# A change to a kernel

A Trainium2 kernel in raw Bass. Each change is traced through the code before it is run; then its result is given, and at the end why.

## The inputs

From the reference program:

~~~python
D_MODEL = 1024
BATCH = 1
SEQ = 512
DEPTH = 1
CHUNK = 64
Q_BLOCK = 128
NORM_EPS = 1e-6
MLA_HEADS = 8
MLA_Q_RANK = 384
MLA_KV_RANK = 256
MLA_NOPE = 64
MLA_ROPE = 32
MLA_QK_DIM = MLA_NOPE + MLA_ROPE
MLA_V = 64
ROPE_THETA = 10000.0
FOX_HEADS = 8
FOX_HEAD_DIM = 64
FOX_WIDTH = FOX_HEADS * FOX_HEAD_DIM
SSM_HEADS = 16
SSM_HEAD_DIM = 64
SSM_INNER = SSM_HEADS * SSM_HEAD_DIM
SSM_GROUPS = 2
SSM_STATE = 128
SSM_CONV = 4
SSM_XBC = SSM_INNER + 2 * SSM_GROUPS * SSM_STATE
D_FF = 2816
FFN_CONV = 3
N_BRANCH = 3
MLA_OUT = MLA_HEADS * MLA_V
MLA_IN = MLA_Q_RANK + MLA_KV_RANK + MLA_ROPE
FOX_IN = 3 * FOX_WIDTH + FOX_HEADS
SSM_IN = SSM_INNER + SSM_XBC + SSM_HEADS
GATE_IN = N_BRANCH * D_MODEL
D_IN = MLA_IN + FOX_IN + SSM_IN + GATE_IN
PLE_DIM = 256
BRANCH_WIDTH = D_MODEL // 2
N_BRANCH_2 = 4
SG_BLOCK = 128
SG_GROUPS = 4
SG_WIDTH = BRANCH_WIDTH
GLA_HEADS = 4
GLA_DK = 64
GLA_DV = BRANCH_WIDTH // GLA_HEADS
GLA_RANK = 16
GLA_TAU = 16.0
ATT_HEADS = 8
ATT_BAND = 9
def setup_inputs(seed=0):
    out = dict(first_inputs(seed))
    for name, value in second_inputs(seed + 1).items():
        if name != "x":
            out[name + "_2"] = value
    return out
def setup_inputs(seed=0):
    import zlib
    import numpy as np
    out = dict(_drawn_inputs(seed))
    spreads = {}
    factors = {'norm_mix_g': 3.041,
     'b_gate': 8.0,
     'mla_q_norm_g': 8.0,
     'mla_kv_norm_g': 8.0,
     'mla_q_gain': 8.0,
     'mla_k_gain': 8.0,
     'fox_q_gain': 8.0,
     'fox_k_gain': 8.0,
     'ssm_conv_b': 22.78,
     'ssm_D': 180.979,
     'ssm_norm_g': 20.242,
     'norm_ffn_g': 3.566,
     'ffn_conv_b': 7.219,
     'sg_ln_g_2': 42.073,
     'sg_ln_b_2': 172.765,
     'gla_b_a_2': 5.881,
     'gla_norm_g_2': 37.459,
     'conv_dw_b_2': 19.132,
     'conv_ln_g_2': 145.233,
     'conv_ln_b_2': 200.0,
     'b_gate_2': 29.6,
     'norm3_g_2': 200.0,
     'b_ple_gate_2': 200.0,
     'norm1_g_2': 2.783,
     'sg_b_2': 29.363,
     'gla_w_a2_2': 3.502,
     'att_rel_bias_2': 24.466,
     'norm2_g_2': 8.0,
     'p_2': 8.0,
     'w_ple_gate_2': 8.0,
     'w_ple_2': 8.0}
    for name, (base, spread) in spreads.items():
        noise = np.random.default_rng([zlib.crc32(name.encode()), seed]).standard_normal(out[name].shape)
        drawn = base * np.exp(spread * noise) if base else spread * noise
        out[name] = __import__('jax').numpy.asarray(drawn.astype(out[name].dtype))
    for name, factor in factors.items():
        out[name] = (out[name] * factor).astype(out[name].dtype)
    return out
~~~

## The kernel

This version passes the check below. Parts that the changes do not touch are left out, as marked.

~~~python
from contextlib import ExitStack
import numpy as np
import concourse.bass as bass
from concourse import mybir
F32 = mybir.dt.float32
F32R = mybir.dt.float32r
I32 = mybir.dt.int32
ALU = mybir.AluOpType
ACT = mybir.ActivationFunctionType
AX = mybir.AxisListType.X
P = 128
# ... lines 12 to 19 stand in the diff
    KT = DM // P
    ROPE = 32
    NOPE = 64
    DQ = NOPE + ROPE
    HEADS = 8
    HD = 64
    SH = A["ssm_D"].shape[1]
    QR = A["mla_w_uq"].shape[1]
# ... lines 28 to 34 stand in the diff
    STEPS = 4 * NT
    PAIR_BANK = 7
# ... lines 37 to 42 left out
    first, second = ([(n, *x) for x in branch_order(4)] for n in range(2))
# ... lines 44 to 49 left out
    stages = STAGES if STOP is None else STAGES[:STAGES.index(STOP) + 1]
    with ExitStack() as ctx:
        def sb(name, shape, dt=F32):
            return ctx.enter_context(nc.sbuf_tensor(name, shape, dt))
        def sem(name):
            return ctx.enter_context(nc.semaphore(name))
        with ExitStack() as again:
            spare_r = again.enter_context(nc.sbuf_tensor("spare_r", [P, NT * DM], F32R))
        X = sb("X", [P, NT, DM])
# ... lines 59 to 68 left out
        AREA = 25600
        WH = sb("WH", [P, RING, SLAB], F32R)
        with ExitStack() as again:
            WL = again.enter_context(nc.sbuf_tensor("WL", [P, RING, SLAB], F32R))
        W = sb("W", [P, RING, SLAB])
        with ExitStack() as again:
            arena_r = again.enter_context(nc.sbuf_tensor("arena_r", [P, AREA], F32R))
        with ExitStack() as again:
            again.enter_context(nc.sbuf_tensor("before_slots", [P, 14336], F32))
            slots_r = again.enter_context(nc.sbuf_tensor("slots_r", [P, 8192], F32R))
# ... lines 79 to 102 left out
        ps = [ctx.enter_context(nc.psum_tensor(f"ps{i}", [P, 512], F32)) for i in range(NB)]
        def split_at(off, *shape):
            return at(off, *shape, area=arena_r)
# ... lines 106 to 131 left out
        def plain(ap):
            return ap.bitcast(F32)
        def at(off, *shape, area=None):
            n = int(np.prod(shape))
            v = (arena if area is None else area)[:, off:off + n]
            if len(shape) == 1:
                return v
            names = "abcd"[:len(shape)]
            return v.rearrange(f"p ({' '.join(names)}) -> p {' '.join(names)}",
                               **{c: s for c, s in zip(names, shape)})
        def bc(ap, shape):
            return ap.to_broadcast(shape)
        pe_done = sem("pe_done")
# ... lines 145 to 147 left out
        slab_lo = sem("slab_lo")
        slab_piece = sem("slab_piece")
        hi_ready = sem("hi_ready")
# ... lines 151 to 200 left out
        acc_ready = sem("acc_ready")
        act_ready = sem("act_ready")
        y_split = sem("y_split")
        sum_ready = sem("sum_ready")
        prod_ready = sem("prod_ready")
# ... lines 206 to 209 left out
        h_ready = sem("h_ready")
# ... lines 211 to 222 left out
        pool_zero = sem("pool_zero")
# ... lines 224 to 239 left out
        b11_in, b12_in, b21_in, b22_in = sem("b11_in"), sem("b12_in"), sem("b21_in"), sem("b22_in")
        f1_in = [sem(f"f1_in{j}") for j in range(4)]
        t1_made, t2_made, t3_made, t4_made = sem("t1_made"), sem("t2_made"), sem("t3_made"), sem("t4_made")
        part_done = sem("part_done")
        chain_read = sem("chain_read")
        squared = sem("squared")
        s1_made, s2_made, s3_made, s4_made = sem("s1_made"), sem("s2_made"), sem("s3_made"), sem("s4_made")
        form_hi = sem("form_hi")
        a_forms, b_forms, c_forms = sem("a_forms"), sem("b_forms"), sem("c_forms")
# ... lines 249 to 257 left out
        def win(c0, c1, name="w_in"):
            return A[name][0, :, c0:c1].rearrange("(k p) n -> p k n", p=P)
# ... lines 260 to 280 left out
        def band_p():
            q = at(18432, 2560)
            return by_tile(q[:, 0:256], q[:, 256:768], q[:, 768:1536], q[:, 1536:2560])
# ... lines 284 to 315 left out
        def pcol(name, k, n=1):
            return par[:, col[name] + k:col[name] + k + n]
        HOME, DONE = {}, {}
        slabs = []
        release = []
        stage_slabs = []
# ... lines 322 to 328 left out
        BIAS = 14336
        GLU, CONV = 23040, 6144
        first_params = [p for p in place if p[1] < P]
        slab_of = {}
        def use(eng, name):
            eng.wait_ge(pe_done, DONE[name])
            return ps[HOME[name][0]]
        def freed(ins, name):
            ins.then_inc(bank_free[HOME[name][0]], 1)
        def taken(eng, name):
            eng.wait_ge(bank_free[HOME[name][0]], HOME[name][1] + 1)
# ... lines 340 to 344 left out
        CHUNKS, PAIRS, FORMS = 4, 4, 7
        PARTS = [("P1", 0, "A", "b11", 0, 0), ("P5", 3, "C", "t1", 2, 1), ("P2", 1, "B", "b21", 0, 0),
                 ("P6", 4, "A", "t2", 0, 1), ("P3", 6, "C", "b22", 0, 1), ("P7", 5, "A", "t3", 2, 1),
                 ("P4", 2, "A", "t4", 2, 0)]
        PART_BANKS = {"A": 0, "B": 2, "C": 4}
        FORM_HI, FORM_LO, RAW_SLOTS, RELU, SQ = 0, 7168, 14336, 22528, 23552
        XN_OF = {4: (RAW_SLOTS, RAW_SLOTS + 4096)}
        raw_of, f2_slabs = {}, []
# ... lines 353 to 368 left out
        def part_end(c, name, t=1):
            return part_done, 14 * c + 2 * [p[0] for p in PARTS].index(name) + t + 1
# ... lines 371 to 376 stand in the diff
        @block.tensor
        def _(pe):
# ... lines 379 to 393 left out
            def slab(kt, cols, *pieces):
                i = len(slabs)
                slabs.append((kt, cols, pieces))
# ... lines 397 to 402 stand in the diff
            def product(out_, st, mv, first, last, chained=False):
                pe.matmul(out_, st[0], mv[0], start=first, stop=False, skip_group_check=chained)
                pe.matmul(out_, st[0], mv[1], start=False, stop=False, skip_group_check=chained)
                return pe.matmul(out_, st[1], mv[0], start=False, stop=last, skip_group_check=chained)
# ... lines 407 to 484 left out
            def norm(tag, n):
                norm_now[:] = [tag, n, [0, 0]]
                norm_half(0)
# ... lines 488 to 802 left out
            def pe_down(tag, name, k0, kn, need):
                full = A[name][0].rearrange("(k p) n -> p k n", p=P)
                ht = pair(0, kn)
                asked = [0]
                def src(k, t):
                    if asked[0] <= k:
                        pe.wait_ge(h_ready, need - kn + k + 1)
                        asked[0] = k + 1
# ... lines 811 to 825 stand in the diff
                        c = 2576 + 512 * i + 256 * j
                        w = slab(KT, 256, win(c, c + 256, "w_in_2"))
# ... lines 828 to 998 left out
            def pe_ple():
# ... lines 1000 to 1023 left out
                for t in range(NT):
                    b = bank(("pg", t, 1))
                    for k in range(KT):
                        if t == 0 and k == 4:
                            ws.append(slab(4, 512, full[:, 4:8, 512:1024]))
                        mm = product(b[:, :], hnt(k, t), [x[:, k % 4, :] for x in ws[k // 4]], k == 0, k == KT - 1)
                    mm.then_inc(pe_done, 1)
                slab_read()
# ... lines 1032 to 1040 stand in the diff
            for s in stages:
                program[s]()
# ... lines 1043 to 1045 left out
        def _(sp):
# ... lines 1047 to 1072 left out
            def chunk_weights(c):
# ... lines 1074 to 1088 left out
                sp.wait_ge(*part_end(c - 1, "P3"))
                second_weights(c, "b11", b11_in)
                sp.wait_ge(*part_end(c - 1, "P7"))
                second_weights(c, "b12", b12_in)
                sp.wait_ge(*part_end(c - 1, "P4"))
# ... lines 1094 to 1100 stand in the diff
                        chunk_weights(c)
# ... lines 1102 to 1105 left out
                if i == 1:
                    xr = A["x"][0].rearrange("(t p) d -> p t d", p=P)
                    for t in range(2, NT):
                        sp.dma_start(X[:, t, :], xr[:, t, :]).then_inc(x_in[t], 16)
                    for ap, start, n in first_params[1:]:
                        sp.dma_start(rows[start % P:start % P + n, start // P, 0:ap.shape[1]], ap)\
# ... lines 1112 to 1118 stand in the diff
                for ap in pieces:
                    n = ap.shape[-1]
                    sp.dma_start(dst[:, :, c:c + n], ap).then_inc(slab_in[i % RING], 16)
# ... lines 1122 to 1135 left out
        def _(pool):
            chain = [0]
            def link(ins):
                chain[0] += 1
                ins.then_inc(pool_chain, 1)
                pool.wait_ge(pool_chain, chain[0])
# ... lines 1142 to 1203 left out
            def attention(first, steps, p):
                for step in range(steps):
                    pool.wait_ge(sums_inverted, first + step + 1)
                    s = 2 * (step % STEPS) + 1
# ... lines 1208 to 1214 stand in the diff
            def pool_norm1():
                pool.wait_ge(rel_tab, 1)
                pool.dma_start(rel_dram, at(512, 640)[0:HEADS, :]).then_inc(rel_out, 16)
                pool.wait_ge(rel_out, 16)
            def pool_convin():
# ... lines 1220 to 1223 left out
                bias = at(BIAS, HEADS, 512)
                for h in range(HEADS):
# ... lines 1226 to 1232 stand in the diff
                boundary(pool, gpsimd_end, k)
        @block.scalar
        def _(act):
# ... lines 1236 to 1238 left out
            def split(upto):
                while made[0] < min(upto + 1, len(slabs)):
# ... lines 1241 to 1247 stand in the diff
                        if what < 4:
                            act.wait_ge(f1_in[what], 16 * c)
                        else:
                            arrived(c, PARTS[what - 4][3])
                    else:
# ... lines 1253 to 1258 stand in the diff
                else:
                    act.wait_ge({"t1": t1_made, "t2": t2_made, "t3": t3_made, "t4": t4_made}[source], c + 1)
# ... lines 1261 to 1271 left out
            def result(name):
                split(slab_of[name] + 1)
                return use(act, name)
            def link(ins):
                chain[0] += 1
                ins.then_inc(act_chain, 1)
                act.wait_ge(act_chain, chain[0])
# ... lines 1279 to 1293 left out
            def act_norm(n, gain, tag=None):
# ... lines 1295 to 1300 stand in the diff
                    cols = slice(half * S // 2, (half + 1) * S // 2)
# ... lines 1302 to 1305 left out
                if tag is None:
# ... lines 1307 to 1318 left out
                        square(t, n)
# ... lines 1320 to 1326 stand in the diff
                    if t == NT - 1:
# ... lines 1328 to 1336 stand in the diff
                for now in range(steps + LAG):
                    if now < steps:
                        tag, j, pair, t = step_of(tags, now)
# ... lines 1340 to 1465 left out
                def silu(c):
                    act.wait_ge(acc_ready, c + 1)
                    dst = acc[:, c % 3, :] if c < 8 else BC[:, c - 8, :]
                    act.activation(dst, acc[:, c % 3, :], ACT.Silu).then_inc(act_ready, 1)
# ... lines 1470 to 1561 left out
                        rows_high("G2", n)
                    gate_out("G2", n, kind, cc, j)
# ... lines 1564 to 1592 stand in the diff
                    for c in range(4):
                        b = result((name, c))
                        src = backwards(b[:, :]) if name == "aq" else in_tiles(b[:, :])
# ... lines 1596 to 1714 left out
                def high(i, first, n):
                    src = raw[:, 1 + first:1 + first + n, :].rearrange("p a b -> p (a b)")
                    act.activation(form(i, first, n, "hi"), src, ACT.Copy).then_inc(form_hi, 1)
# ... lines 1718 to 1741 left out
            def act_ple():
# ... lines 1743 to 1763 left out
                for t in range(NT):
# ... lines 1765 to 1773 left out
                    act.activation(stat2[:, t:t + 1], stat2[:, t:t + 1], ACT.Sqrt, bias=stat[:, t:t + 1],
                                   scale=1.0 / DM).then_inc(norm_root, 1)
                    if t < NT - 1:
                        act.activation(stat2[:, 24 + t:25 + t], ones[:, 0:1], ACT.Sigmoid)
            program = {
# ... lines 1779 to 1787 stand in the diff
            }
            for k, s in enumerate(stages):
# ... lines 1790 to 1794 left out
        def _(dve):
# ... lines 1796 to 1799 left out
            def split(upto):
                while made[0] < min(upto + 1, len(slabs)):
                    j = made[0]
# ... lines 1803 to 1808 stand in the diff
                        if what >= 4:
                            sums_of(c, PARTS[what - 4][3])
# ... lines 1811 to 1816 stand in the diff
                if source in ("b21", "t2"):
                    dve.wait_ge(t4_made, c + 1)
                if source in ("b22", "t2"):
                    dve.wait_ge(t1_made, c + 1)
# ... lines 1821 to 1837 left out
            def result(name):
                split(slab_of[name] + 1)
                return use(dve, name)
            def copied(name):
                split(slab_of[name] + 1)
                taken(dve, name)
            def high():
                highs[0] += 1
                dve.wait_ge(hi_ready, highs[0])
# ... lines 1847 to 1851 left out
            def link(ins):
                chain[0] += 1
                ins.then_inc(dve_chain, 1)
                dve.wait_ge(dve_chain, chain[0])
# ... lines 1856 to 1905 left out
            def dve_norm(n, gain, tag=None):
# ... lines 1907 to 1922 left out
                if tag is None:
# ... lines 1924 to 1937 left out
                    lows(1)
# ... lines 1939 to 1952 stand in the diff
                    for t in range(NT):
# ... lines 1954 to 1956 left out
                lows(0, 0, KT // 2)
# ... lines 1958 to 1964 stand in the diff
                def least(step):
                    tag, j, pair, t = step_of(tags, step)
# ... lines 1967 to 1994 left out
                    src = backwards(b[:, :]) if tag == "band" else in_tiles(b[:, :])
# ... lines 1996 to 2098 left out
                freed(dve.tensor_scalar(Ka[:, :, :, HD + 1], f, -1.0, None, ALU.mult), "FT")
# ... lines 2100 to 2350 left out
            def add(tag, t, half):
                b = result((tag, t, half))
                sl = slice(half * 512, (half + 1) * 512)
                freed(dve.tensor_tensor(X[:, t, sl], X[:, t, sl], b[:, :], ALU.add), (tag, t, half))
            def dve_add(tag):
# ... lines 2356 to 2389 stand in the diff
                    split(i + 1)
# ... lines 2391 to 2567 left out
                def sum3(c):
                    s = chunk_slots(c)
                    dve.wait_ge(b22_in, 16 * (c + 1))
                    dve.wait_ge(b12_in, 16 * (c + 1))
                    dve.wait_ge(*slab_before(c, "t3"))
                    dve.tensor_tensor(raw_slot(s["t3"])[0], raw_slot(s["b22"])[0], raw_slot(s["b12"])[0], ALU.subtract)\
                        .then_inc(t3_made, 1)
# ... lines 2575 to 2579 left out
                    dve.tensor_tensor(raw_slot(s["t2"])[0], raw_slot(s["t3"])[0], raw_slot(s["b11"])[0], ALU.add)\
# ... lines 2581 to 2584 left out
                    dve.tensor_tensor(raw_slot(s["b12"])[0], raw_slot(s["b22"])[0], raw_slot(s["t2"])[0], ALU.subtract)\
                        .then_inc(t1_made, 1)
                def sum4(c):
                    s = chunk_slots(c)
                    dve.wait_ge(b21_in, 16 * (c + 1))
                    dve.wait_ge(*slab_before(c, "t4"))
                    dve.wait_ge(t2_made, c + 1)
                    dve.tensor_tensor(raw_slot(s["t4"])[0], raw_slot(s["b21"])[0], raw_slot(s["t2"])[0], ALU.subtract)\
                        .then_inc(t4_made, 1)
                def square(i, tile):
                    dve.wait_ge(squared, 2 * i + tile + 1)
                def low(i, first, n, made_ready):
                    highs2[0] += 1
                    dve.wait_ge(form_hi, highs2[0])
                    src = raw[:, 1 + first:1 + first + n, :].rearrange("p a b -> p (a b)")
                    dve.tensor_tensor(form(i, first, n, "lo"), src, plain(form(i, first, n, "hi")), ALU.subtract)\
                        .then_inc(made_ready, 1)
# ... lines 2602 to 2662 left out
            def dve_ple():
# ... lines 2664 to 2695 left out
                for t in range(NT):
# ... lines 2697 to 2705 left out
                    dve.tensor_scalar(X[:, t, :], xf[:, t, :], stat2[:, t:t + 1], None, ALU.mult).then_inc(x_ready, 1)
# ... lines 2707 to 2715 stand in the diff
            for k, s in enumerate(stages):
# ... lines 2717 to 2738 left out
~~~

## The check

Each version is built for the chip and then run in the instruction-level simulator with its race detector on. The run must end, and the outputs must be finite and agree with the reference within bounds. A version can fail by a data race, a semaphore race, a deadlock, NaN or inf, wrong values, a read of memory that it has not written, or a refusal by the build. The simulator fills memory that was never written with NaN and refuses most reads of bytes that still belong to an earlier tile. The race detector takes semaphore waits and drains, with what follows from them, as order. Queue order serves between TensorE's matmuls and transposes, except in the row-tile case below; on another engine it does not order a compute instruction's write after an earlier compute instruction's read, whatever the distance. It also counts as data races, when nothing orders them, two engines on one PSUM bank and 32-partition quadrant, reads included; two matmuls from different row tiles of one tiling mode into one bank and quadrant; and two Pool instructions in which different Q7 cores both read or both write the same 16 partitions, the cores being counted from each operand's start partition. A wait on an engine's compute instruction covers its earlier compute instructions. Most reads of SBUF or PSUM bytes last written under another tensor's name are refused, padding included.

## Change 1, to the kernel above

~~~diff
--- before.py
+++ after.py
@@ -12,8 +12,24 @@
 EPS = 1e-6
 NEG = -1e30
 STOP = None
-STAGES = ["init", "mla", "ssm", "gates1", "wout1", "ffn1a", "down1a", "ffn1b", "down1b",
+STAGES = ["init", "mla", "ssm", "gates1", "wout1", "ffn1",
           "convin", "band", "sgu", "gla", "gates2", "wout2", "ffn2", "ple"]
+class Seven:
+    def __init__(self, tag, pairs, sem, hi, lo):
+        self.tag, self.pairs, self.hi, self.lo, self.first = tag, pairs, hi, lo, []
+        self.b11_in, self.b12_in = sem(tag + "_b11_in"), sem(tag + "_b12_in")
+        self.b21_in, self.b22_in = sem(tag + "_b21_in"), sem(tag + "_b22_in")
+        self.t1_made, self.t2_made = sem(tag + "_t1_made"), sem(tag + "_t2_made")
+        self.t3_made, self.t4_made = sem(tag + "_t3_made"), sem(tag + "_t4_made")
+        self.part_done, self.chain_read = sem(tag + "_part_done"), sem(tag + "_chain_read")
+        self.s1_made, self.s2_made = sem(tag + "_s1_made"), sem(tag + "_s2_made")
+        self.s3_made, self.s4_made = sem(tag + "_s3_made"), sem(tag + "_s4_made")
+        self.form_hi = sem(tag + "_form_hi")
+        self.a_forms, self.b_forms, self.c_forms = sem(tag + "_a_forms"), sem(tag + "_b_forms"), sem(tag + "_c_forms")
+    def before(self, c):
+        return sum(self.pairs[:c])
+    def chunk(self, i):
+        return max(c for c in range(len(self.pairs)) if self.before(c) <= i)
 def build(nc, A, out):
     S, DM = A["x"].shape[1:]
     NT = S // P
@@ -28,7 +44,6 @@
     KVR = A["mla_w_ukv"].shape[1]
     DFF = A["ffn_w_down"].shape[1]
     FT = DFF // P
-    FA = FT // 2 + 1
     RING = 3
     SLAB = 256 * KT
     NB = 8
@@ -371,6 +386,26 @@
         def form(i, first, n, area):
             off = (FORM_HI if area == "hi" else FORM_LO) + (i % PAIRS) * FORMS * 256 + first * 256
             return at(off, 256 * n, area=arena_r)
+        def part_end_of(g, c, name, t=1):
+            return g.part_done, 14 * c + 2 * [p[0] for p in PARTS].index(name) + t + 1
+        def form_of(g, i, first, n, area):
+            off = (g.hi if area == "hi" else g.lo) + (i - g.before(g.chunk(i))) * FORMS * 256 + first * 256
+            return at(off, 256 * n, area=arena_r)
+        F1 = Seven("dn1", [2, 3, 3, 3], sem, 0, 5376)
+        tap_made = sem("tap_made")
+        F1_BLOCKS = {"b21": 14336, "t4": 14336, "b11": 15872, "b12": 17408, "t1": 17408, "b22": 18944}
+        F1_T3, F1_PAIR, F1_CONV, F1_ACC = 12800, 10752, 20480, 22544
+        F1_N = 1536
+        part_of = {}
+        def part_raw(c, source):
+            if source == "t2":
+                return W[:, (F1.first[c] - 3) % RING, 0:F1_N]
+            return at(F1_T3 if source == "t3" else F1_BLOCKS[source], F1_N)
+        def part_low(c, source):
+            if source in ("b21", "t2", "t3"):
+                return WL[:, (F1.first[c] - {"b21": 1, "t2": 2, "t3": 3}[source]) % RING, 0:F1_N]
+            off = F1_BLOCKS[source] - RAW_SLOTS
+            return slots_r[:, off:off + F1_N]
         NORMS = {0: 0, 1: 1, 2: 2, 3: 3, 4: 4, "final": 5}
         SSQ = {0: 0, "ssm": 4, 1: 8, 2: 12, 3: 16, 4: 20, "final": 24}
         block = ctx.enter_context(nc.Block())
@@ -397,6 +432,8 @@
                 release.append(None)
                 pe.wait_ge(slab_lo, i + 1)
                 low = WL[:, i % RING, :] if i not in raw_of else raw_slot(raw_of[i])[1]
+                if i in part_of:
+                    low = part_low(part_of[i][0], PARTS[part_of[i][1]][3])
                 return [w[:, 0:kt * cols].rearrange("p (k n) -> p k n", k=kt) for w in (WH[:, i % RING, :], low)]
             def slab_read():
                 release[-1] = (pe_done, len(DONE))
@@ -811,15 +848,56 @@
                     return [h[:, k, t * P:(t + 1) * P] for h in ht]
                 for half in range(2):
                     gemm_t_long(tag, full, 512 * half, src, half, k0, kn)
-            def pe_ffn1(i0, i1):
-                for i in range(i0, i1):
-                    c = i * P
-                    w = slab(KT, 256, win(c, c + P, "ffn_w_up"), win(DFF + c, DFF + c + P, "ffn_w_up"))
-                    if i == 0:
-                        gemm_f_by_halves(("up", i), w, 2)
-                    else:
-                        gemm_f(("up", i), w, KT, 0, 2, hn)
-                    slab_read()
+            def pe_ffn1():
+                done = 0
+                for c in range(len(F1.pairs)):
+                    for i in range(done, min(FT, 2 * F1.before(c + 1) + 1)):
+                        w = slab(KT, 256, win(i * P, i * P + P, "ffn_w_up"), win(DFF + i * P, DFF + i * P + P, "ffn_w_up"))
+                        if i == 0:
+                            gemm_f_by_halves(("up", i), w, 2)
+                            ring[:] = [6, 7, 2, 3]
+                        else:
+                            gemm_f(("up", i), w, KT, 0, 2, hn)
+                        slab_read()
+                        done = i + 1
+                    down_parts(c)
+                ring[:] = list(range(NB))
+            def down_parts(c):
+                F1.first.append(len(slabs))
+                pairs, last = F1.pairs[c], c == len(F1.pairs) - 1
+                asked = {}
+                def part_slab(m):
+                    part_of[len(slabs)] = (c, m)
+                    return slab(pairs, 512)
+                def products(m, w, ks):
+                    name, f, group, source, t0, cols = PARTS[m]
+                    forms = F1.a_forms if f == 0 else F1.b_forms if f <= 3 else F1.c_forms
+                    for t in range(2):
+                        if ks[0] == 0 and name in ("P1", "P5", "P2"):
+                            bank((F1.tag, c, group, t), counted=False, pinned=PART_BANKS[group] + t)
+                        elif ks[0] == 0:
+                            pe.wait_ge(F1.chain_read, 8 * c + {"P6": 0, "P3": 2, "P7": 4, "P4": 6}[name] + t + 1)
+                        b = ps[PART_BANKS[group] + t]
+                        for k in ks:
+                            if t == 0:
+                                pe.wait_ge(forms, F1.before(c) + k + 1)
+                            st = [form_of(F1, F1.before(c) + k, f, 1, h)[:, t * P:(t + 1) * P] for h in ("hi", "lo")]
+                            mm = product(b[:, :], st, [x[:, k, :] for x in w],
+                                         k == 0 and name in ("P1", "P5", "P2"), k == pairs - 1, True)
+                        if ks[-1] == pairs - 1:
+                            mm.then_inc(F1.part_done, 1)
+                    if ks[-1] == pairs - 1:
+                        release[F1.first[c] + m] = part_end_of(F1, c, name)
+                products(0, part_slab(0), range(pairs))
+                m = 1
+                if last:
+                    ws = [part_slab(1), part_slab(2)]
+                    for ks in (range(pairs - 1), range(pairs - 1, pairs)):
+                        for j in range(2):
+                            products(1 + j, ws[j], ks)
+                    m = 3
+                for m in range(m, len(PARTS)):
+                    products(m, part_slab(m), range(pairs))
             def pe_band():
                 for i, name in enumerate(("aq", "ak")):
                     for j in range(2):
@@ -1032,9 +1110,7 @@
             program = {
                 "init": lambda: (pe_init(), norm("n1", 0)), "mla": pe_mla,
                 "ssm": pe_ssm, "gates1": pe_gates1,
-                "wout1": lambda: (pe_wout("wo1", "w_out", 8, 8192), norm("n2", 1)), "ffn1a": lambda: pe_ffn1(0, FA),
-                "down1a": lambda: pe_down("dn1a", "ffn_w_down", 0, FA, FA), "ffn1b": lambda: pe_ffn1(FA, FT),
-                "down1b": lambda: (pe_down("dn1b", "ffn_w_down", FA, FT - FA, FT), norm("n3", 2)),
+                "wout1": lambda: (pe_wout("wo1", "w_out", 8, 8192), norm("n2", 1)), "ffn1": lambda: (pe_ffn1(), norm("n3", 2)),
                 "convin": pe_convin, "band": pe_band, "sgu": pe_sgu, "gla": pe_gla, "gates2": pe_gates2,
                 "wout2": lambda: (pe_wout("wo2", "w_out_2", 16, 0), norm("n4", 3)), "ffn2": lambda: (pe_ffn2(), norm("n5", 4)), "ple": pe_ple,
             }
@@ -1094,7 +1170,25 @@
                 second_weights(c, "b22", b22_in)
                 sp.wait_ge(*release[f2_slabs[11 * c]])
                 first_weights(c, 3)
+            down1 = A["ffn_w_down"][0].rearrange("(k p) n -> p k n", p=P)
+            def down_blocks(c):
+                if c == 0:
+                    sp.wait_ge(pe_done, DONE["n2", 1, KT // 2 - 1])
+                else:
+                    sp.wait_ge(*part_end_of(F1, c - 1, "P4"))
+                pairs = F1.pairs[c]
+                for name, loaded_sem in (("b22", F1.b22_in), ("b12", F1.b12_in), ("b11", F1.b11_in), ("b21", F1.b21_in)):
+                    k0, n0 = 2 * F1.before(c) + int(name[1]) - 1, 512 * (int(name[2]) - 1)
+                    dst = at(F1_BLOCKS[name], pairs * 512).rearrange("p (k n) -> p k n", k=pairs)
+                    sp.dma_start(dst, down1[:, k0:2 * F1.before(c + 1):2, n0:n0 + 512]).then_inc(loaded_sem, 16)
+            ffn1_first = stage_slabs[stages.index("ffn1") - 1] + 1
             for i, (kt, cols, pieces) in enumerate(slabs):
+                if i == ffn1_first + 3:
+                    down_blocks(0)
+                if i - 10 in F1.first[:-1]:
+                    down_blocks(F1.first.index(i - 10) + 1)
+                if i in part_of:
+                    continue
                 if i in f2_slabs[3:]:
                     c, j = divmod(f2_slabs.index(i), 11)
                     if j == 0 or (c, j) == (0, 4):
@@ -1112,7 +1206,9 @@
                             .then_inc(first_params_in, 16)
                 if i == RING:
                     parameters()
-                if i >= RING:
+                if i - 7 in F1.first:
+                    sp.wait_ge(*release[i - 4])
+                elif i >= RING:
                     sp.wait_ge(*release[i - RING])
                 dst = W[:, i % RING, 0:kt * cols].rearrange("p (k n) -> p k n", k=kt)
                 c = 0
@@ -1208,7 +1304,7 @@
                     pool.tensor_scalar(weights(p, s), weights(p, s), rowinv[:, s:s + 1], None, ALU.mult)\
                         .then_inc(odd_weights_ready, 1)
             def pool_ffn1():
-                pool.memset(at(12288, 4, 516)[:, :, 0:2], 0.0).then_inc(pool_zero, 1)
+                pool.memset(at(F1_CONV, 4, 516)[:, :, 0:2], 0.0).then_inc(pool_zero, 1)
             def pool_gla():
                 pool.memset(at(16384, NT, 2, 256), 0.0).then_inc(pool_zero, 1)
                 pool.memset(at(8192, 4, S), 0.0).then_inc(pool_zero, 1)
@@ -1226,7 +1322,7 @@
                     src = bass.AP(rel_dram.tensor, h * 640, [[1, P], [1, 512]])
                     pool.dma_start(bias[:, h, :], src).then_inc(rel_tiles, 16)
                 pool.memset(at(GLU, 4, 542)[:, :, 0:30], 0.0).then_inc(pool_zero, 1)
-            program = {"init": lambda: (pool_init(), pool_norm1()), "mla": pool_heads, "band": lambda: attention(2 * STEPS, STEPS, band_p()), "ssm": pool_ssm, "ffn1a": pool_ffn1, "gla": pool_gla, "convin": pool_convin}
+            program = {"init": lambda: (pool_init(), pool_norm1()), "mla": pool_heads, "band": lambda: attention(2 * STEPS, STEPS, band_p()), "ssm": pool_ssm, "ffn1": pool_ffn1, "gla": pool_gla, "convin": pool_convin}
             for k, s in enumerate(stages):
                 if s in program:
                     program[s]()
@@ -1241,7 +1337,12 @@
                     j = made[0]
                     n = slabs[j][0] * slabs[j][1]
                     src = W[:, j % RING, :]
-                    if j in raw_of:
+                    if j in part_of:
+                        c, m = part_of[j]
+                        act.wait_ge(*release[j - RING])
+                        src = part_raw(c, PARTS[m][3])
+                        block_ready(c, PARTS[m][3])
+                    elif j in raw_of:
                         c, what = divmod(f2_slabs.index(j), 11)
                         act.wait_ge(*release[j - RING])
                         src = raw_slot(raw_of[j])[0]
@@ -1253,6 +1354,11 @@
                         act.wait_ge(slab_in[j % RING], 16 * loaded(j))
                     act.activation(WH[:, j % RING, 0:n], src[:, 0:n], ACT.Copy).then_inc(slab_hi, 1)
                     made[0] += 1
+            def block_ready(c, source):
+                if source[0] == "b":
+                    act.wait_ge({"b11": F1.b11_in, "b21": F1.b21_in, "b22": F1.b22_in}[source], 16 * (c + 1))
+                else:
+                    act.wait_ge({"t1": F1.t1_made, "t2": F1.t2_made, "t3": F1.t3_made, "t4": F1.t4_made}[source], c + 1)
             def arrived(c, source):
                 if source[0] == "b":
                     act.wait_ge({"b11": b11_in, "b21": b21_in, "b22": b22_in}[source], 16 * (c + 1))
@@ -1295,6 +1401,8 @@
                 def added(t):
                     if tag == "ffn2":
                         taken(act, ("dn2", CHUNKS - 1, "C" if t < 2 else "A", t % 2))
+                    elif tag == "ffn1":
+                        taken(act, (F1.tag, len(F1.pairs) - 1, "C" if t < 2 else "A", t % 2))
                     else:
                         taken(act, (tag, t, 1))
                 def evict(half):
@@ -1320,7 +1428,7 @@
                     split(1)
                     evict(1)
                     return
-                if tag != "ffn2":
+                if tag not in ("ffn1", "ffn2"):
                     act_only_splits(tag)
                 act.activation(hb[:, 7:8], ones[:, 0:1], ACT.Sqrt)
                 for t in range(NT):
@@ -1328,9 +1436,9 @@
                         evict(0)
                     added(t)
                     square(t, n)
-                    if tag == "ffn2" and t == 1:
-                        split(stage_slabs[-2] + 1)
-                split(stage_slabs[-2] + 2 if tag == "ffn2" else slab_of[tag, 0, 1] + 2)
+                    if tag in ("ffn1", "ffn2") and t == 1:
+                        split(stage_slabs[stages.index(tag)] + 1)
+                split(stage_slabs[stages.index(tag)] + 2 if tag in ("ffn1", "ffn2") else slab_of[tag, 0, 1] + 2)
                 evict(1)
             def attention(tags, first, p, pts, beside_scores=None):
                 steps = len(tags) * STEPS
@@ -1564,29 +1672,60 @@
             def act_only_splits(tag):
                 for half in range(2):
                     split(slab_of[tag, 0, half] + 1)
-            def act_ffn1(i0, i1):
-                raw, acc, p, hh = at(12288, 2, 2, 516), at(14352, 2, 2, S), at(16400, 2, S), split_at(0, i1 - i0, S)
+            def act_ffn1():
+                raw, acc, q = at(F1_CONV, 2, 2, 516), at(F1_ACC, 2, 2, S), at(F1_PAIR, 8, 256)
                 act.wait_ge(pool_zero, 3)
                 n0 = 12
-                def silu(i):
+                def high(i, first, n):
+                    src = q[:, 1 + first:1 + first + n, :].rearrange("p a b -> p (a b)")
+                    act.activation(form_of(F1, i, first, n, "hi"), src, ACT.Copy).then_inc(F1.form_hi, 1)
+                def tap(i, c):
+                    b = use(act, (("up", i), c))
+                    k = i + c * FT
+                    if i >= 2:
+                        act.wait_ge(acc_ready, n0 + 2 * (i - 2) + c + 1)
+                    freed(act.activation(raw[:, i % 2, c, 2:2 + S], b[:, :], ACT.Copy), (("up", i), c))
+                    if i >= 2:
+                        act.wait_ge(prod_ready, i - 1)
+                    taken(act, (("up", i), c))
+                    act.activation(acc[:, i % 2, c, :], raw[:, i % 2, c, 0:S], ACT.Identity,
+                                   scale=pcol("ffn_w0", k), bias=pcol("ffn_b", k)).then_inc(tap_made, 1)
+                def forms(i):
+                    pair = i // 2
+                    c = F1.chunk(pair)
+                    if i % 2 == 0:
+                        act.wait_ge(prod_ready, i + 1)
+                        if c > 0 and pair == F1.before(c):
+                            act.wait_ge(*part_end_of(F1, c - 1, "P1"))
+                        high(pair, 0, 1)
+                    else:
+                        act.wait_ge(F1.s1_made, pair + 1)
+                        high(pair, 1, 3)
+                        act.wait_ge(F1.s4_made, pair + 1)
+                        high(pair, 4, 3)
+                c = 0
+                for i in range(FT):
+                    n, p = slab_of[("up", i), 1], F1.first[c]
+                    split(n + 2 if n < p - 1 else n + 1)
+                    tap(i, 0)
+                    tap(i, 1)
                     act.wait_ge(acc_ready, n0 + 2 * i + 1)
                     act.activation(acc[:, i % 2, 0, :], acc[:, i % 2, 0, :], ACT.Silu).then_inc(act_ready, 1)
-                def high(i):
-                    act.wait_ge(prod_ready, i + 1)
-                    act.activation(hh[:, i - i0, :], p[:, i % 2, :], ACT.Copy).then_inc(hi_ready, 1)
-                for i in range(i0, i1 + 2):
-                    if i < i1:
-                        for c in range(2):
-                            b = result((("up", i), c))
-                            if i >= 2:
-                                act.wait_ge(acc_ready, n0 + 2 * (i - 2) + c + 1)
-                            freed(act.activation(raw[:, i % 2, c, 2:2 + S], b[:, :], ACT.Copy), (("up", i), c))
-                            if i == i1 - 1 and c == 0:
-                                split(slab_of[("up", i), c] + 2)
-                    if i0 <= i - 1 < i1:
-                        silu(i - 1)
-                    if i - 2 >= i0:
-                        high(i - 2)
+                    if n < p - 1:
+                        forms(i)
+                    if n == p - 2:
+                        split(p + 1)
+                    if n == p - 1:
+                        if c == len(F1.pairs) - 1:
+                            split(p + 1)
+                            forms(i)
+                            split(p + 2)
+                        else:
+                            split(p + 2)
+                            forms(i)
+                        for m in range(3, 9 if c < len(F1.pairs) - 1 else 7):
+                            split(p + m)
+                        c += 1
             def act_band():
                 QT, KT_, V = at(8192, 4, S), at(10240, 4, S), at(12288, NT, 512)
                 for name, dst, sc in (("aq", QT, -HD ** -0.5), ("ak", KT_, 1.0)):
@@ -1779,9 +1918,7 @@
                 "init": lambda: (act_init(), act_norm(0, "mix_g")), "mla": act_mla,
                 "ssm": act_ssm, "gates1": act_gates1,
                 "wout1": lambda: act_norm(1, "ffn_g", "wo1"),
-                "ffn1a": lambda: act_ffn1(0, FA),
-                "down1a": lambda: act_only_splits("dn1a"), "ffn1b": lambda: act_ffn1(FA, FT),
-                "down1b": lambda: act_norm(2, "norm1", "dn1b"), "convin": act_convin, "band": act_band, "sgu": act_sgu,
+                "ffn1": lambda: (act_ffn1(), act_norm(2, "norm1", "ffn1")), "convin": act_convin, "band": act_band, "sgu": act_sgu,
                 "gla": act_gla, "gates2": act_gates2,
                 "wout2": lambda: act_norm(3, "norm2", "wo2"),
                 "ffn2": lambda: (act_ffn2(), act_norm(4, "norm3", "ffn2")), "ple": act_ple,
@@ -1803,6 +1940,10 @@
                     n = slabs[j][0] * slabs[j][1]
                     dve.wait_ge(slab_hi, j + 1)
                     raw, low = W[:, j % RING, :], WL[:, j % RING, :]
+                    if j in part_of:
+                        c, m = part_of[j]
+                        raw, low = part_raw(c, PARTS[m][3]), part_low(c, PARTS[m][3])
+                        block_free(c, PARTS[m][3])
                     if j in raw_of:
                         raw, low = raw_slot(raw_of[j])
                         c, what = divmod(f2_slabs.index(j), 11)
@@ -1811,6 +1952,19 @@
                     dve.tensor_tensor(low[:, 0:n], raw[:, 0:n], plain(WH[:, j % RING, 0:n]),
                                       ALU.subtract).then_inc(slab_lo, 1)
                     made[0] += 1
+            def block_free(c, source):
+                p = F1.first[c]
+                if source == "b11":
+                    dve.wait_ge(F1.t2_made, c + 1)
+                if source == "b21":
+                    dve.wait_ge(*release[p - 1])
+                if source == "b22":
+                    dve.wait_ge(F1.t1_made, c + 1)
+                if source == "t2":
+                    dve.wait_ge(*release[p - 2])
+                    dve.wait_ge(F1.t4_made, c + 1)
+                if source == "t3":
+                    dve.wait_ge(slab_lo, p + 4)
             def sums_of(c, source):
                 if source == "b11":
                     dve.wait_ge(t2_made, c + 1)
@@ -1939,14 +2093,14 @@
                     return
                 if n == 1:
                     dve.wait_ge(x_again, 16)
-                if tag == "ffn2":
-                    add_part = dve_ffn2()
+                if tag in ("ffn1", "ffn2"):
+                    add_part = dve_ffn1() if tag == "ffn1" else dve_ffn2()
                     for m in (5, 6):
                         for t in range(2):
-                            add_part(CHUNKS - 1, m, t)
+                            add_part(len(F1.pairs) - 1 if tag == "ffn1" else CHUNKS - 1, m, t)
                             if m == 5:
                                 made(t)
-                    split(stage_slabs[-2] + 1)
+                    split(stage_slabs[stages.index(tag)] + 1)
                 else:
                     for t in range(NT):
                         add(tag, t, 0)
@@ -1958,7 +2112,7 @@
                 made(NT - 2)
                 lows(0, KT // 2, KT)
                 made(NT - 1)
-                split(stage_slabs[-2] + 2 if tag == "ffn2" else slab_of[tag, 0, 1] + 2)
+                split(stage_slabs[stages.index(tag)] + 2 if tag in ("ffn1", "ffn2") else slab_of[tag, 0, 1] + 2)
                 lows(1)
             def attention(tags, first, p, pts, mask, dst, beside_scores=None):
                 steps = len(tags) * STEPS
@@ -2356,34 +2510,121 @@
                 for half in range(2):
                     for t in range(NT):
                         add(tag, t, half)
-            def dve_ffn1(i0, i1):
-                raw, acc, p = at(12288, 2, 2, 516), at(14352, 2, 2, S), at(16400, 2, S)
-                hh, hl = split_at(0, i1 - i0, S), split_at((i1 - i0) * S, i1 - i0, S)
-                for i in range(i0, i1 + 2):
-                    if i < i1:
-                        for c in range(2):
-                            k = i + c * FT
-                            y, r = acc[:, i % 2, c, :], raw[:, i % 2, c, :]
-                            copied((("up", i), c))
-                            if i >= 2:
-                                dve.wait_ge(prod_ready, i - 1)
-                            link(dve.tensor_scalar(y, r[:, 0:S], pcol("ffn_w0", k), pcol("ffn_b", k), ALU.mult, ALU.add))
-                            link(dve.scalar_tensor_tensor(y, r[:, 1:1 + S], pcol("ffn_w1", k), y, ALU.mult, ALU.add))
-                            dve.scalar_tensor_tensor(y, r[:, 2:2 + S], pcol("ffn_w2", k), y, ALU.mult, ALU.add)\
-                                .then_inc(acc_ready, 1)
-                            if i == i1 - 1 and c == 0:
-                                split(slab_of[("up", i), c] + 2)
-                    if i0 <= i - 1 < i1:
-                        dve.wait_ge(act_ready, 12 + i)
-                        dve.wait_ge(acc_ready, 12 + 2 * i)
-                        if i >= 3:
-                            dve.wait_ge(h_ready, i - 2)
-                        dve.tensor_tensor(p[:, (i - 1) % 2, :], acc[:, (i - 1) % 2, 0, :],
-                                          acc[:, (i - 1) % 2, 1, :], ALU.mult).then_inc(prod_ready, 1)
-                    if i - 2 >= i0:
-                        high()
-                        dve.tensor_tensor(hl[:, i - 2 - i0, :], p[:, i % 2, :], plain(hh[:, i - 2 - i0, :]),
-                                          ALU.subtract).then_inc(h_ready, 1)
+            def dve_ffn1():
+                raw, acc, q = at(F1_CONV, 2, 2, 516), at(F1_ACC, 2, 2, S), at(F1_PAIR, 8, 256)
+                A21, A11, A12, A22, S1, S2, S3, S4 = [q[:, j, :] for j in range(8)]
+                form_highs = [0]
+                def taps(i):
+                    for c in range(2):
+                        k = i + c * FT
+                        y, r = acc[:, i % 2, c, :], raw[:, i % 2, c, :]
+                        dve.wait_ge(tap_made, 2 * i + c + 1)
+                        link(dve.scalar_tensor_tensor(y, r[:, 1:1 + S], pcol("ffn_w1", k), y, ALU.mult, ALU.add))
+                        dve.scalar_tensor_tensor(y, r[:, 2:2 + S], pcol("ffn_w2", k), y, ALU.mult, ALU.add)\
+                            .then_inc(acc_ready, 1)
+                def gated(i):
+                    dve.wait_ge(act_ready, 12 + i + 1)
+                    dve.wait_ge(acc_ready, 12 + 2 * i + 2)
+                    dst = q[:, 0:2, :][:, ::-1, :] if i % 2 == 0 else q[:, 2:4, :]
+                    g = acc[:, i % 2].rearrange("p c (a b) -> p c a b", a=2)
+                    dve.tensor_tensor(dst, g[:, 0], g[:, 1], ALU.mult).then_inc(prod_ready, 1)
+                    dve.wait_ge(prod_ready, i + 1)
+                def low(i, first, n, made_ready):
+                    form_highs[0] += 1
+                    dve.wait_ge(F1.form_hi, form_highs[0])
+                    src = q[:, 1 + first:1 + first + n, :].rearrange("p a b -> p (a b)")
+                    dve.tensor_tensor(form_of(F1, i, first, n, "lo"), src, plain(form_of(F1, i, first, n, "hi")),
+                                      ALU.subtract).then_inc(made_ready, 1)
+                def forms(i):
+                    pair = i // 2
+                    if i % 2 == 0:
+                        if pair > 0:
+                            dve.wait_ge(F1.c_forms, pair)
+                        dve.tensor_tensor(S3, A11, A21, ALU.subtract).then_inc(F1.s3_made, 1)
+                        low(pair, 0, 1, F1.a_forms)
+                        return
+                    dve.tensor_tensor(S1, A21, A22, ALU.add).then_inc(F1.s1_made, 1)
+                    dve.wait_ge(F1.s1_made, pair + 1)
+                    dve.tensor_tensor(S2, S1, A11, ALU.subtract).then_inc(F1.s2_made, 1)
+                    dve.wait_ge(F1.s2_made, pair + 1)
+                    dve.tensor_tensor(S4, A12, S2, ALU.subtract).then_inc(F1.s4_made, 1)
+                    dve.wait_ge(F1.s3_made, pair + 1)
+                    dve.wait_ge(F1.s4_made, pair + 1)
+                    low(pair, 1, 3, F1.b_forms)
+                    low(pair, 4, 3, F1.c_forms)
+                def block(c, source):
+                    return part_raw(c, source)[:, 0:512 * F1.pairs[c]]
+                def sum3(c):
+                    dve.wait_ge(F1.b22_in, 16 * (c + 1))
+                    dve.wait_ge(F1.b12_in, 16 * (c + 1))
+                    dve.tensor_tensor(block(c, "t3"), block(c, "b22"), block(c, "b12"), ALU.subtract)\
+                        .then_inc(F1.t3_made, 1)
+                def sums21(c):
+                    dve.wait_ge(F1.b11_in, 16 * (c + 1))
+                    dve.wait_ge(*release[F1.first[c] - 3])
+                    dve.wait_ge(F1.t3_made, c + 1)
+                    dve.tensor_tensor(block(c, "t2"), block(c, "t3"), block(c, "b11"), ALU.add).then_inc(F1.t2_made, 1)
+                    dve.wait_ge(F1.t2_made, c + 1)
+                    dve.tensor_tensor(block(c, "t1"), block(c, "b22"), block(c, "t2"), ALU.subtract)\
+                        .then_inc(F1.t1_made, 1)
+                def sum4(c):
+                    dve.wait_ge(slab_lo, F1.first[c] + 3)
+                    dve.wait_ge(F1.t2_made, c + 1)
+                    dve.tensor_tensor(block(c, "t4"), block(c, "b21"), block(c, "t2"), ALU.subtract)\
+                        .then_inc(F1.t4_made, 1)
+                def add_part(c, m, t):
+                    name, f, group, source, t0, cols = PARTS[m]
+                    sl = slice(512 * cols, 512 * cols + 512)
+                    dve.wait_ge(*part_end_of(F1, c, name, t))
+                    if name in ("P1", "P5") and c > 0:
+                        taken(dve, (F1.tag, c - 1, "B", t))
+                        taken(dve, (F1.tag, c - 1, "A", t))
+                    elif name not in ("P1", "P5"):
+                        dve.wait_ge(F1.chain_read, 8 * c + {"P2": 0, "P6": 2, "P3": 4, "P7": 4, "P4": 6}[name] + t + 1)
+                    b = ps[PART_BANKS[group] + t]
+                    ins = dve.tensor_tensor(X[:, t0 + t, sl], X[:, t0 + t, sl], b[:, :], ALU.add)
+                    if name in ("P2", "P3", "P4"):
+                        freed(ins, (F1.tag, c, group, t))
+                    else:
+                        ins.then_inc(F1.chain_read, 1)
+                def add_parts(c, m):
+                    for t in range(2):
+                        add_part(c, m, t)
+                c = 0
+                for i in range(FT):
+                    n, p = slab_of[("up", i), 1], F1.first[c]
+                    last = c == len(F1.pairs) - 1
+                    if n < p - 1:
+                        split(n + 2)
+                    if n == p - 4 and c > 0:
+                        sum3(c)
+                    if n == p - 3 and c == 0:
+                        sum3(c)
+                    if n == p - 3:
+                        sums21(c)
+                    if n == p - 1 and not last:
+                        split(p + 2)
+                        sum4(c)
+                    taps(i)
+                    gated(i)
+                    if n < p - 1:
+                        forms(i)
+                    if n == p - 2:
+                        split(p + 1)
+                    if n == p - 1:
+                        if last:
+                            forms(i)
+                            split(p + 2)
+                            sum4(c)
+                        add_parts(c, 0)
+                        split(p + 3)
+                        if not last:
+                            forms(i)
+                        for m in range(1, 7 if not last else 5):
+                            add_parts(c, m)
+                            split(p + m + 3 if not last else min(p + m + 3, p + 6))
+                        c += 1
+                return add_part
             def dve_band():
                 bias = at(BIAS, HEADS, 512)
                 for i in range(slab_of["aq", 0], slab_of["av", NT - 1, 0]):
@@ -2707,9 +2948,7 @@
             program = {
                 "init": lambda: (dve_init(), dve_norm(0, "mix_g")), "mla": dve_mla,
                 "ssm": dve_ssm, "gates1": dve_gates1, "wout1": lambda: dve_norm(1, "ffn_g", "wo1"),
-                "ffn1a": lambda: dve_ffn1(0, FA),
-                "down1a": lambda: dve_add("dn1a"), "ffn1b": lambda: dve_ffn1(FA, FT),
-                "down1b": lambda: dve_norm(2, "norm1", "dn1b"), "convin": dve_convin, "band": dve_band, "sgu": dve_sgu,
+                "ffn1": lambda: dve_norm(2, "norm1", "ffn1"), "convin": dve_convin, "band": dve_band, "sgu": dve_sgu,
                 "gla": dve_gla, "gates2": dve_gates2, "wout2": lambda: dve_norm(3, "norm2", "wo2"),
                 "ffn2": lambda: dve_norm(4, "norm3", "ffn2"), "ple": dve_ple,
             }
~~~

### Trace

1. The diff, hunk by hunk.
- `STAGES`: four ffn1/down1 stages become one, `ffn1`. Class `Seven` adds 18 semaphores. `FA` goes.
- Layout: `F1` has pairs [2,3,3,3], `tap_made`, forms at 0 and 5376, `F1_PAIR` 10752, `F1_T3` 12800, blocks 14336..20480, `F1_CONV` 20480, `F1_ACC` 22544. `part_raw` and `part_low` also use W/WL ring slots.
- PE: `slab` picks `part_low`. `pe_ffn1` has bank ring [6,7,2,3], and `down_parts` uses banks 0 to 5.
- SP: `down_blocks`, part slabs skipped, and a different release for slab p+7.
- Pool: the memset moves to `F1_CONV`.
- ACT: part case in `split`, `block_ready`, norm branches, new `act_ffn1` (first tap, Silu, form highs).
- DVE: part case in `split`, `block_free`, norm branches, new `dve_ffn1` (taps, gate, forms, block sums, adds into X).
- Three program tables change.

2. Layout. Forms are 3·7·256 = 5376 columns, so hi is 0..5376 and lo 5376..10752. The pair area is 2048, to 12800; t3 is 1536, to 14336; four blocks reach 20480; conv is 2064, to 22544; acc is 2048, to 24592, under `AREA` 25600. Nothing overlaps.

3. Slab numbering. FT = 22. Chunk 0 takes up tiles 0..4, chunk 1 takes 5..10, chunk 2 takes 11..16 and chunk 3 takes 17..21. Seven part slabs follow each chunk. With the first up slab as u, `F1.first` is u+5, u+18, u+31, u+43. For tile 4, n = u+4 = p−1 with p = u+5. The pair sum is 11 = FT/2, so every tile is used.

4. Counts that carry on. `acc_ready` still gains 44 (2 per tile), `act_ready` 22 and `prod_ready` 22. `hi_ready` loses 22 on ACT, and the DVE's `highs[0]` loses the same 22 calls. The `h_ready` readers visible are in `pe_down`, no longer called. Semaphore totals cannot be formed from the printed lines.

5. Do ring slots used as scratch collide? The t2 raw goes to W slot p%3 after `dve.wait_ge(*release[F1.first[c] - 3])`. The t3 low lands on the same bytes after `dve.wait_ge(slab_lo, p + 4)`, which covers the t2 low at slab p+3 and the earlier DVE reads. The b21 low waits `release[p - 1]`, and the t2 low waits `release[p - 2]` and `t4_made`. These close.

6. The block sums on DVE. `sum3` waits for b22 and b12. `sums21` waits for b11, `t3_made` and the W slot. The t1 write over b12 follows `t2_made`, itself after `t3_made`. `sum4` overwrites b21 after `slab_lo` p+3, so after slab p+2's low. It therefore needs slab p+2 split by both ACT and DVE first.

7. Does the order of splits on ACT and DVE agree around the last up tile of chunk 0? ACT by hand:
- Tile 3, n = p−2: `split(n + 2 if n < p - 1 else n + 1)` makes slabs through p. After taps, Silu and forms, `split(p + 1)` runs. `slab_hi` now reaches p+2.
- Tile 4, n = p−1: `split(n + 1)` is split(p), nothing to do. Then `tap(4, 0)` and `tap(4, 1)`. Then `act.wait_ge(acc_ready, n0 + 2 * i + 1)`, which is 21. Only after the Silu comes `split(p + 2)`, the first call that makes slab p+2's high half.

8. DVE by hand:
- Tile 3: `split(n + 2)` reaches p. After `taps(3)`, `gated(3)` and `forms(3)` comes `split(p + 1)`. `acc_ready` stands at 12 + 8 = 20.
- Tile 4: `n < p - 1` is false. `if n == p - 1 and not last:` holds, so `split(p + 2)` runs before `taps(i)`. Its one new slab is j = p+2, whose first line is `dve.wait_ge(slab_hi, j + 1)`, that is p+3.

ACT has issued p+2 increments of `slab_hi` and the next lies behind its wait for `acc_ready` 21. The increment that makes 21 is in `taps(4)`, behind the DVE's wait for p+3.

9. Can anything else break the cycle? `slab_hi` is incremented only in ACT's `split` among the printed lines, and in this stage `acc_ready` only by the DVE's final tap. `tap(4, c)` needs `acc_ready` 12+2·2+c+1, at most 18, and `prod_ready` 3, both present, so ACT does arrive at the Silu wait. On DVE, slabs p and p+1 have been made already, so nothing earlier blocks differently. An offset in what `slab_of` means would not help: both engines test the same n, and ACT reaches only p+1 at n = p−2. Each engine queue is in order, so neither instruction can be passed. The cycle stands for every schedule.

10. Last chunk for comparison: `not last` is false, so the DVE runs `taps(21)` first and splits p+2 only after `forms(i)`. ACT likewise makes p+2 after the Silu and forms. That chunk agrees; chunks 0, 1 and 2 have the cycle.

11. SP's changed wait. For slab p+7 it is `release[i - 4]` = P6's end. The DMA target, slot (p+1)%3, held the t2 low that P6 reads, so the DMA is safe. WH slot (p+1)%3, however, belongs to slab p+4 (P3). ACT's `split(p + 7)` waits only for `slab_in`, after `split(p + 6)` waited for P6. No printed wait orders ACT's WH write after P3's matmuls. That is a second fault, a data race, but at slab p+7, beyond the stop of step 9.

12. PSUM. The B banks 2 and 3 are shared with the up ring. `freed(ins, (F1.tag, c, group, t))` releases them after P2's add, and ACT's `freed` releases the up tiles. The body of `bank` is left out, and so is `loaded`, which must not count the unloaded part slabs.

13. Weighing. The crossed waits at tile 4 of chunk 0, `slab_hi` p+3 on DVE against `acc_ready` 21 on ACT, are certain and come before the WH race of step 11. The forecast is a deadlock in stage `ffn1`.

Verdict before the run: it deadlocks (chance of passing: 3 in 100).

### Result

The version deadlocked.

~~~text
DeadlockException: Deadlock detected!
simulate(): machine quiescent with 6 timeline(s) still parked — deadlock:
  Core 0: DVE waits for ACT, ACT waits for DVE.
  Core 0: DVE is stuck at I-15342 (EventSemaphore, just before kernel.py:1952): slab_hi (Sem112) is 53 and must be >= 54. ACT I-12334 (Activation, kernel.py:1355) would add 1, but comes 2 instructions after I-12331, where ACT is stuck; 140 more instructions would add to it.
  Core 0: ACT is stuck at I-12331 (Activation, kernel.py:1713): acc_ready (Sem169) is 20 and must be >= 21. DVE I-15350 (TensorScalarPtr, kernel.py:2523) would add 1, but comes 5 instructions after I-15342, where DVE is stuck; 35 more instructions would add to it.
  Core 0: PL is stuck at I-11291 (EventSemaphore, just before kernel.py:1317): pe_done (Sem100) is 349 and must be >= 387. PE I-4159 (Matmult, kernel.py:443) would add 1, but comes 89 instructions after I-4051, where PE is stuck; 299 more instructions would add to it.
  Core 0: PE is stuck at I-4051 (EventSemaphore, just before kernel.py:441): slab_lo (Sem113) is 53 and must be >= 54. DVE I-15343 (TensorTensor, kernel.py:1952) would add 1, but comes 1 instruction after I-15342, where DVE is stuck; 140 more instructions would add to it.
  Core 0: SP is stuck at I-10842 (DMACopy, kernel.py:1217): dn1_part_done (Sem239) is 4 and must be >= 8. PE I-4058 (Matmult, kernel.py:443) would add 1, but comes 6 instructions after I-4051, where PE is stuck; 51 more instructions would add to it.
~~~

## Trying a fix

Steps 7 and 8 found it: the DVE's `slab_hi` 54 is slab p+2 = 53, and ACT's `acc_ready` 21 lies in `taps(4)`. ACT must split p+2 before its Silu wait, matching the DVE. Step 11's `WH` race needs ACT to wait for P3 at slab p+7.

~~~diff
--- before.py
+++ after.py
@@ -1353,4 +1353,6 @@
                     else:
                         act.wait_ge(slab_in[j % RING], 16 * loaded(j))
+                    if j - 7 in F1.first:
+                        act.wait_ge(*release[j - RING])
                     act.activation(WH[:, j % RING, 0:n], src[:, 0:n], ACT.Copy).then_inc(slab_hi, 1)
                     made[0] += 1
@@ -1710,4 +1712,6 @@
                     tap(i, 0)
                     tap(i, 1)
+                    if n == p - 1 and c < len(F1.pairs) - 1:
+                        split(p + 2)
                     act.wait_ge(acc_ready, n0 + 2 * i + 1)
                     act.activation(acc[:, i % 2, 0, :], acc[:, i % 2, 0, :], ACT.Silu).then_inc(act_ready, 1)
@@ -1722,5 +1726,4 @@
                             split(p + 2)
                         else:
-                            split(p + 2)
                             forms(i)
                         for m in range(3, 9 if c < len(F1.pairs) - 1 else 7):
~~~

After both taps, slab p+2's high half needs only `release[p - 1]` and `b21_in`, neither of which needs `taps(i)`, so the DVE goes on. The new wait for P3 closes no cycle: the DVE itself waits for P3 in `add_parts(c, 4)` before it splits p+7. The main risk is the left-out `loaded`, which must skip the part slabs, then faults later in chunks 1 to 3 and in the norm that the stop hid. A pass is somewhat likelier than not. Chance of passing: 62 in 100.

The patched version passed the check.

The run confirms that the crossed waits are gone and that the combined patch passes, in the simulator and not on a chip. It cures the deadlock. The `WH` wait was not tested alone, and it gives up ACT's overlap with P3 at slab p+7. "ACT must split" is too strong: the DVE's `split(p + 2)` and `sum4(c)` could move behind `gated(i)`. SP's old `release[i - RING]` is another place for the second wait.

## Why change 1 failed

The rule comes from code and message: each engine meets its waits in program order, so a half slab must not stand behind a wait that its partner serves only after receiving it. Before the change, ACT's Silu ran a tile behind its splits, and SP's wait for `release[i - RING]` covered `WH` as well.

A chip would hang too: the Trainium skill, "Debugging Trainium Hangs", names an unsatisfiable set of semaphore waits as a cause.

The trace in hindsight. The forecast was right, and for the right cause. Steps 7 and 8 decided it.

One step is false. Step 1 says "Three program tables change"; four do, those of PE, Pool, ACT and DVE.

Step 11's second fault was never reached in the failing version, and no run had it alone. It holds for chunks 0 to 2; after the last chunk, ACT's `added(0)` and `added(1)` wait for the adds of P3 before slab p+7 is split. The patched version waits for P3's release at every slab p+7.

Step 12 left `bank` and `loaded` open, and step 4 the semaphore totals. The deadlock does not settle `bank` and `loaded`; the patched version passes with them unchanged.

To carry over. When two engines each make half of a weight slab inside hand-placed `split` calls, compare for every tile, the last before a block included, the upper slab index each has reached before its next wait on the other.
